# A change to a kernel

A Trainium2 kernel in raw Bass. Each change is traced through the code before it is run; then its result is given, and at the end why.

## The inputs

From the reference program:

~~~python
D_MODEL = 1024
BATCH = 1
SEQ = 256
DEPTH = 2
GRID_W = 64
CTX_LEN = 256
N_MIXERS = 2
N_ATTN_LAYERS = (DEPTH + N_MIXERS - 1) // N_MIXERS
N_RET_LAYERS = DEPTH // N_MIXERS
HEAD_DIM = 64
N_HEADS = D_MODEL // HEAD_DIM
N_KV_HEADS = N_HEADS // 4
GQA_GROUP = N_HEADS // N_KV_HEADS
WINDOW = 128
ATTN_BLOCK = 128
ATTN_PROJ = (N_HEADS + 2 * N_KV_HEADS) * HEAD_DIM
RET_HEADS = D_MODEL // 256
RET_QK_DIM = D_MODEL // RET_HEADS
RET_V_DIM = 2 * D_MODEL // RET_HEADS
RET_VWIDTH = 2 * D_MODEL
RET_CHUNK = 128
RET_PROJ = 2 * D_MODEL + 2 * RET_VWIDTH
D_FF = -(-8 * D_MODEL // (3 * 256)) * 256
ROPE_BASE = 10000.0
EPS = 1e-6
NEG_INF = -1e30
CHUNK = 64
WIN_CHUNKS = WINDOW // CHUNK
BAND = (WIN_CHUNKS + 1) * CHUNK
ATTN_WIDTH = D_MODEL // 2
N_Q_HEADS = ATTN_WIDTH // HEAD_DIM
N_KV_HEADS_2 = N_Q_HEADS // 4
KV_WIDTH = N_KV_HEADS_2 * HEAD_DIM
LRU_WIDTH = D_MODEL
LRU_BLOCKS = 16
LRU_BLOCK = LRU_WIDTH // LRU_BLOCKS
CONV_WIDTH = 4
LRU_C = 8.0
N_MEM = 256
def setup_inputs(seed=0):
    out = dict(first_inputs(seed))
    for name, value in second_inputs(seed + 1).items():
        if name != "x":
            out[name + "_2"] = value
    return out
def setup_inputs(seed=0):
    import zlib
    import numpy as np
    out = dict(_drawn_inputs(seed))
    spreads = {}
    factors = {'norm1_g': 6.348,
     'norm2_g': 5.336,
     'attn_q_norm': 8.0,
     'attn_k_norm': 8.0,
     'attn_sink': 8.0,
     'ret_gn_g': 8.0,
     'gate_bias_2': 3.754,
     'attn_sinks_2': 200.0,
     'lru_ba_2': 64.0,
     'lru_bx_2': 200.0,
     'mem_norm_2': 8.0,
     'ffn1_norm_2': 8.0,
     'w_attn_out_2': 12.498,
     'conv_w_2': 7.709,
     'conv_b_2': 64.0,
     'lru_wa_2': 8.0,
     'lru_wx_2': 24.435,
     'lru_lambda_2': 8.0,
     'ffn2_norm_2': 8.0,
     'w_lru_out_2': 2.852}
    for name, (base, spread) in spreads.items():
        noise = np.random.default_rng([zlib.crc32(name.encode()), seed]).standard_normal(out[name].shape)
        drawn = base * np.exp(spread * noise) if base else spread * noise
        out[name] = jnp.asarray(drawn.astype(out[name].dtype))
    for name, factor in factors.items():
        out[name] = (out[name] * factor).astype(out[name].dtype)
    return out
~~~

## The kernel

This version passes the check below. Parts that the changes do not touch are left out, as marked.

~~~python
from contextlib import ExitStack
import numpy as np
import concourse.bass as bass
from concourse import mybir
F32 = mybir.dt.float32
F32R = mybir.dt.float32r
ALU = mybir.AluOpType
ACT = mybir.ActivationFunctionType
P = 128
D = 1024
DC = D // P
S = 256
FF = 2816
FC = FF // P
COLS = 256
KCH = 4
SLOTS = 4
# ... lines 18 to 21 left out
RH, RQ, RV = 4, 256, 512
# ... lines 23 to 32 left out
        half = axis // 2
# ... lines 34 to 65 left out
class Job:
    def __init__(self, unit_chunks, ends, iters, acts_from=0):
# ... lines 68 to 70 left out
        self.body = len(unit_chunks)
        self.per = len(ends)
        self.unit0 = self.block0 = self.unit_step = self.block_step = 0
        assert self.body % SLOTS == 0 and self.per % 2 == 0
    def unit(self, l, it, p):
        return self.unit0 + p + it * self.body + (l * self.unit_step if self.unit_step else 0)
# ... lines 77 to 82 left out
    def loaded(self, l, it, p):
        return 16 * (self.unit0 // SLOTS + p // SLOTS + 1) + it * (16 * self.body // SLOTS) \
            + (l * (16 * self.unit_step // SLOTS) if self.unit_step else 0)
def columns(k_chunks, n):
    per_block = [KCH] * (k_chunks // KCH) + ([k_chunks % KCH] if k_chunks % KCH else [])
    blocks = 2
    while len(per_block) * blocks % SLOTS:
# ... lines 90 to 93 left out
SECOND = ["gua", "dna", "memk", "memv", "xr", "yr", "q", "kvlru", "gates", "cq", "lru_out", "attn_out",
          "mem_out", "w_out", "gub", "dnb"]
def plan():
    two = lambda n: columns(DC, n)
    jobs = {
# ... lines 99 to 103 left out
        "attn_out": columns(4, D), "lru_out": two(D), "mem_out": columns(4, D), "w_out": two(D),
# ... lines 105 to 107 left out
    for name in FIRST + SECOND:
# ... lines 109 to 111 left out
        u += jobs[name].iters * jobs[name].body
# ... lines 113 to 121 left out
def side_unit(k):
    first = JOBS[SIDE[0]]
    name = SIDE[0] if k < first.body * first.iters else SIDE[1]
    k -= 0 if name == SIDE[0] else first.body * first.iters
    return name, k // JOBS[name].body, k % JOBS[name].body
SIDE_UNITS = sum(JOBS[n].body * JOBS[n].iters for n in SIDE)
# ... lines 128 to 133 left out
        name, it, p = side_unit(k)
# ... lines 135 to 155 left out
def build(nc, a, out, const_at):
    J = JOBS
    st = ExitStack()
    with st:
# ... lines 160 to 163 left out
        raw = sb("raw", [P, SLOTS, KCH, COLS])
        w_hi = sb("w_hi", [P, SLOTS, KCH, COLS], F32R)
        w_lo = sb("w_lo", [P, SLOTS, KCH, COLS], F32R)
        xT = sb("xT", [P, DC, 2 * S])
        h_hi = sb("h_hi", [P, DC, 2 * S], F32R)
        h_lo = sb("h_lo", [P, DC, 2 * S], F32R)
# ... lines 170 to 236 left out
        z_hi = h_hi[:].rearrange("p c (u t) -> p (c u) t", u=2)
        z_lo = h_lo[:].rearrange("p c (u t) -> p (c u) t", u=2)
        acc = st.enter_context(nc.psum_tensor("acc", [P, 2, 2, 512], F32))
        wk = st.enter_context(nc.psum_tensor("wk", [P, 4, 512], F32))
# ... lines 241 to 245 left out
        load = [sem(f"load{k}") for k in range(SLOTS)]
# ... lines 247 to 271 left out
        swp_ok, rot_ok, rope_ok = sem("swp_ok"), sem("rot_ok"), sem("rope_ok")
        dx_in, dx_e, dc_e, d_ok, rs_ok, rp_ok, ro_ok = [sem(k) for k in ("dx_in", "dx_e", "dc_e", "d_ok", "rs_ok", "rp_ok", "ro_ok")]
        dx_a, bn_ok, mv_ok, gs_ok, gr_ok, y_ok, yt_ok, z_ok, zh_ok, z_done = [sem(k) for k in (
            "dx_a", "bn_ok", "mv_ok", "gs_ok", "gr_ok", "y_ok", "yt_ok", "z_ok", "zh_ok", "z_done")]
        cur_ok, conv_ok, xch_ok, xc_ok, zero_ok = [sem(k) for k in ("cur_ok", "conv_ok", "xch_ok", "xc_ok", "zero_ok")]
        e2_ok, cl_ok, mu_ok, gx_ok, b_ok, scan_ok, lru_ok, lruh_ok, lru_done = [sem(k) for k in (
            "e2_ok", "cl_ok", "mu_ok", "gx_ok", "b_ok", "scan_ok", "lru_ok", "lruh_ok", "lru_done")]
        vt_ok, v2_ok, bias_ok = sem("vt_ok"), sem("v2_ok"), sem("bias_ok")
        sum2_ok, mg_ok, mgh_ok, mg_done = [sem(k) for k in ("sum2_ok", "mg_ok", "mgh_ok", "mg_done")]
        soft_ok, pad_ok, z_part = [sem(k) for k in ("soft_ok", "pad_ok", "z_part")]
        fin_t, fin_ok, stored = sem("fin_t"), sem("fin_ok"), sem("stored")
        def const(name):
            o, n = const_at[name]
            return a["shape_constants"][:, o:o + n]
        def chunks(w, k0, nk):
            return w[k0 * P:(k0 + nk) * P, :].rearrange("(k p) n -> p k n", p=P)
        def groups_first():
            gs = []
            for h in range(HEADS):
                for ctx in range(2):
                    half = slice(64 * (h % 2), 64 * (h % 2) + 64)
                    keys = slice(S, 2 * S) if ctx else slice(0, 2 * S)
                    tiles = range(2, 4) if ctx else range(4)
                    gs.append(dict(
                        q=[qk[half, h // 2, ctx * S + r * P:ctx * S + (r + 1) * P] for r in range(2)],
                        k=k_dup[half, h // GROUP, keys], nk=keys.stop - keys.start,
                        mask=[window[:, r, keys] for r in range(2)], sink=sinks[:, h:h + 1], scale=HD ** -0.5,
                        v=[v_tok[:, t, 64 * (h // GROUP):64 * (h // GROUP) + 64] for t in tiles],
                        out=o_ps[h // 2 % 2][half, ctx * S:(ctx + 1) * S], pair=h // 2, last=(h % 2 and ctx),
                        probs=probs, probs_t=probs_t, acc=o_ps[h // 2 % 2][:, 0:2 * S],
                        hi=h_hi[:, h // 2, :], lo=h_lo[:, h // 2, :]))
            return gs
        def groups_window():
            gs = []
            for h in range(WH):
                half = slice(64 * (h % 2), 64 * (h % 2) + 64)
                gs.append(dict(
                    q=[q_2[half, h // 2, r * P:(r + 1) * P] for r in range(2)], k=k_d[half, h // 4, :], nk=S,
                    mask=[bias2[:, h % 2, r * S:(r + 1) * S] for r in range(2)], bias=True, sink=sink_l[:, h:h + 1],
                    scale=HD ** -0.5, v=[v_2[:, t, 64 * (h // 4):64 * (h // 4) + 64] for t in range(2)],
                    out=o_ps[h // 2 % 2][half, 0:S], pair=h // 2, last=h % 2, probs=probs2, probs_t=probs_t2,
                    acc=o_ps[h // 2 % 2][:, 0:S], hi=h_hi[:, h // 2, 0:S], lo=h_lo[:, h // 2, 0:S]))
            return gs
        def groups_memory():
            gs = []
            for h in range(MH):
                gs.append(dict(
                    q=[cq_2[:, h, r * P:(r + 1) * P] for r in range(2)], k=km[:, h, :], nk=S, mask=[nomask[:, :]] * 2,
                    sink=None, scale=P ** -0.5, v=[vm[:, t, P * h:P * h + P] for t in range(2)],
                    out=o_ps[h % 2][:, 0:S], pair=PAIRS_WIN + h, last=True, probs=probs2, probs_t=probs_t2, acc=o_ps[h % 2][:, 0:S],
                    hi=h_hi[:, 4 + h, 0:S], lo=h_lo[:, 4 + h, 0:S]))
            return gs
        def normed_in(n, half):
            return nf if not half else nf_c if isinstance(n, int) else nf_m
        def norm_sums(n, half):
            return wk[:, 2 if half else 3, 0:S]
        def attn_base(which, l):
            if which == "first":
                return 0, 0
            return ITEMS0 + l * (ITEMS_WIN + ITEMS_MEM), PAIRS0 + l * (PAIRS_WIN + PAIRS_MEM)
        T_LAG, N_LAG, O_LAG, H_LAG, L_LAG = 3, 2, 5, 7, 8
        def attn_steps(groups):
            return range(2 * len(groups) - 2 + L_LAG + 1)
# ... lines 335 to 344 stand in the diff
            def stream(name, src, l=None):
                job = J[name]
                def one(it):
                    for p in range(job.body):
                        sp.wait_ge(lo_done, job.unit(l, it, p) + 1)
                        s = src(l, it, p)
                        slot = raw[:, p % SLOTS]
                        dst = slot[:, 0:s.shape[1], :] if s.shape[2] == COLS else \
                            slot[:, 0:2, :].rearrange("p k n -> p (k n)").rearrange("p (c j) -> p c j", j=64)
                        sp.dma_start(dst, s).then_inc(load[p % SLOTS], 16)
                if job.iters == 1:
                    one(0)
                else:
                    with sp.Fori(0, job.iters) as it:
                        one(it)
            def plain(w, k_chunks, col0=0, n=None):
                per = -(-k_chunks // KCH)
                n = n or w.shape[-1]
                def src(l, it, p):
                    m = w if l is None else w[l]
                    b, u = divmod(p, per)
                    blocks = 2
                    while per * blocks % SLOTS:
                        blocks += 2
                    k0 = u * KCH
                    view = chunks(m, k0, min(KCH, k_chunks - k0))[:, :, col0:col0 + n]
                    wide = view[:, :, bass.ts(it, blocks * COLS)]
                    return wide[:, :, b * COLS:(b + 1) * COLS]
                return src
            def gate_up(gate, up):
                def src(l, it, p):
                    b, u = divmod(p, 2)
                    m = (gate, up)[b] if l is None else (gate, up)[b][l]
                    return chunks(m, u * KCH, KCH)[:, :, bass.ts(it, COLS)]
                return src
            sp.dma_start(ident[:, :], const("ident")).then_inc(in_prm0, 16)
            sp.dma_start(prm_rows[0:96, 0, :], a["ada_b"].rearrange("l (r f) -> (l r) f", f=P)).then_inc(in_prm0, 16)
            sp.dma_start(prm_rows[96:104, 0, :], a["c"].rearrange("l (r f) -> (l r) f", f=P)).then_inc(in_prm0, 16)
            sp.dma_start(prm_rows[104:112, 0, :], a["c_ctx"].rearrange("(r f) -> r f", f=P)).then_inc(in_prm0, 16)
            sp.dma_start(prm_rows[112:128, 0, :], a["norm1_g"].rearrange("l (r f) -> (l r) f", f=P)).then_inc(in_prm0, 16)
            stream("ada0a", plain(a["ada_w"][0], DC, 0, 2 * D))
            wqkv = a["attn_w_qkv"][0]
            stream("q0", plain(wqkv, DC, 0, D))
            stream("kv0", plain(wqkv, DC, D, 512))
            stream("ada0b", plain(a["ada_w"][0], DC, 2 * D, 4 * D))
            stream("ada1", plain(a["ada_w"][1], DC))
            stream("wo0", plain(a["attn_w_o"][0], DC))
            stream("gu0", gate_up(a["ffn_w_in"][0][:, 0:FF], a["ffn_w_in"][0][:, FF:2 * FF]))
            stream("dn0", plain(a["ffn_w_out"][0], FC))
            wr = a["ret_w_qkvg"][0]
            stream("rq", plain(wr, DC, 0, D))
            stream("rk", plain(wr, DC, D, D))
            stream("rv", plain(wr, DC, 2 * D, 2 * D))
            stream("rg", plain(wr, DC, 4 * D, 2 * D))
            stream("rwo", plain(a["ret_w_o"][0], 16))
            stream("gu1", gate_up(a["ffn_w_in"][1][:, 0:FF], a["ffn_w_in"][1][:, FF:2 * FF]))
            stream("dn1", plain(a["ffn_w_out"][1], FC))
            with sp.Fori(0, LAYERS2) as l:
                stream("gua", gate_up(a["ffn1_w_gate_2"], a["ffn1_w_up_2"]), l)
                stream("dna", plain(a["ffn1_w_down_2"], FC), l)
                stream("memk", plain(a["w_mem_kv_2"], DC, 0, 512), l)
                stream("memv", plain(a["w_mem_kv_2"], DC, 512, 512), l)
                w_in = a["w_in_2"]
                stream("xr", plain(w_in, DC, 768, D), l)
                stream("yr", plain(w_in, DC, 768 + D, D), l)
                def q_unit(l, it, p):
                    rows_l = w_in.rearrange("l k n -> (l k) n")[bass.ds(l * D + p % 2 * KCH * P, KCH * P), :]
                    return chunks(rows_l, 0, KCH)[:, :, p // 2 * COLS:(p // 2 + 1) * COLS]
                stream("q", q_unit, l)
                def kvlru(l, it, p):
                    if p < 2:
                        return chunks(w_in[l], p * KCH, KCH)[:, :, 512:768]
# ... lines 417 to 420 left out
                stream("lru_out", plain(a["w_lru_out_2"], DC), l)
# ... lines 422 to 431 left out
        def _(pool):
# ... lines 433 to 464 left out
            for n, name in enumerate(("ahead", "behind", "since")):
# ... lines 466 to 471 left out
            with pool.Fori(0, LAYERS2) as l:
                pool.wait_ge(xch_ok, 1 + l)
                pool.tensor_tensor(h_lo[:, :, S:2 * S], XC[:], h_hi[:, :, S:2 * S], ALU.subtract).then_inc(xc_ok, 1)
# ... lines 475 to 477 left out
                for h in range(WH):
                    if h == 2:
# ... lines 480 to 482 left out
                        pool.tensor_tensor(h_lo[:, :, S:2 * S], XC[:], h_hi[:, :, S:2 * S], ALU.subtract).then_inc(lru_done, 1)
# ... lines 484 to 489 left out
        def _(pe):
            def unit_ready(job, l, it, p):
                pe.wait_ge(lo_done, job.unit(l, it, p) + SLOTS + 1)
            def slot_free(job, l, it, b):
                pe.wait_ge(acc_free, job.block(l, it, b) + 1)
            def product(name, l=None, hi=h_hi, lo=h_lo, tok=slice(0, S), rows_of=None, needs=None, normed=None, squared=False):
                job = J[name]
                per = job.body // job.per
                def one(it):
                    for p in range(job.body):
                        b, u = divmod(p, per)
                        if u == 0:
                            slot_free(job, l, it, b)
# ... lines 503 to 505 left out
                        nk, s, last = job.unit_chunks[p], p % SLOTS, u == per - 1
                        tokens_major = rows_of if not callable(rows_of) else rows_of(b)
                        if tokens_major:
                            for n, r in enumerate(tokens_major):
                                packed = len(tokens_major) > 2
                                o = acc[:, b % 2, n // 2, (n % 2) * S:(n % 2) * S + S] if packed else acc[:, b % 2, n, 0:S]
                                for k in range(nk):
                                    x = slice(r * P, (r + 1) * P)
                                    kk = u * KCH + k
                                    for i, (xs, ws) in enumerate(((hi, w_hi), (hi, w_lo), (lo, w_hi))):
                                        mm = pe.matmul(o, xs[:, kk, x], ws[:, s, k, :],
                                                       start=(u == 0 and k == 0 and i == 0 and not (packed and n % 2)),
                                                       stop=(last and k == nk - 1 and i == 2), skip_group_check=packed)
                        else:
                            t = tok if not callable(tok) else tok(b)
                            for cb in range(2):
                                o = acc[:, b % 2, cb, 0:t.stop - t.start]
                                for k in range(nk):
                                    kk = u * KCH + k
                                    if normed is not None and cb == 0 and b == 0:
                                        pe.wait_ge(h_ok, normed + kk + 1)
                                    c = slice(cb * P, (cb + 1) * P)
                                    for i, (ws, xs) in enumerate(((w_hi, hi), (w_hi, lo), (w_lo, hi))):
                                        mm = pe.matmul(o, ws[:, s, k, c], xs[:, kk, t],
                                                       start=(u == 0 and k == 0 and i == 0),
                                                       stop=(last and k == nk - 1 and i == 2))
                        mm.then_inc(units_used, 1)
# ... lines 533 to 543 left out
            def modulation_unit(name, it, p):
                job = J[name]
                b, u = divmod(p, 2)
                if u == 0:
                    slot_free(job, None, it, b)
                unit_ready(job, None, it, p)
                for k in range(KCH):
                    for i, ws in enumerate((w_hi, w_lo)):
                        mm = pe.matmul(acc[0:4, b % 2, 0, 0:S], c_parts[:, u * KCH + k, :], ws[:, p % SLOTS, k, :],
                                       start=(u == 0 and k == 0 and i == 0), stop=(u == 1 and k == KCH - 1 and i == 1))
                mm.then_inc(units_used, 1)
# ... lines 555 to 559 left out
            def sum_squares(name, l, n):
                blocks = J[name].iters * J[name].per
                pe.wait_ge(sqb_ok, squared_before(name, l) + n + 1)
                for c in range(2):
                    mm = pe.matmul(wk[:, 3, 0:S], ones[:, :], sq_of[:, n % 2, c, :], start=(n == 0 and c == 0),
                                   stop=(n == blocks - 1 and c == 1))
                if n == blocks - 1:
                    mm.then_inc(ss_ok, 1)
            def norm(n, half, l=None):
                pe.wait_ge(sq_ok, n + 1 if l is None else 7 + l)
                src, dst = normed_in(n, half), norm_sums(n, half)
                for c in range(DC):
                    mm = pe.matmul(dst, ones[:, :], src[:, c, :], start=(c == 0), stop=(c == DC - 1))
                mm.then_inc(ss_ok, 1)
            def turn_in(src, s, banks):
                pe.wait_ge(s, 32)
                for g in range(4):
# ... lines 577 to 581 left out
                    for c in range(2):
                        for r in range(2):
                            f = r * D + (2 * g + c) * P
                            mm = pe.transpose(dst[:, c, r * P:(r + 1) * P], src[:, f:f + P], ident[:, :])
                    mm.then_inc(turned, 1)
            def attention(which, groups, l=None, beside=None, turns={}):
# ... lines 588 to 590 left out
                for i in attn_steps(groups):
                    if i < len(items):
                        g, r = items[i]
                        G = groups[g]
# ... lines 595 to 598 left out
                    if 0 <= j < len(items):
                        g, r = items[j]
                        G = groups[g]
# ... lines 602 to 604 left out
                        for t in range(G["nk"] // P):
                            mm = pe.transpose(pt_ps[j % 2][:, t * P:(t + 1) * P], G["probs"][:, j % 4, t * P:(t + 1) * P], ident[:, :])
                        for n, (name, c) in enumerate(turns.get(j, [])):
                            mm = turn_chunk(name, c, pt_ps[j % 2][:, S + 2 * n:S + 2 * n + 2])
                        mm.then_inc(t_ok, 1)
                    g = group_at(i, O_LAG, groups)
                    if g is not None:
                        G = groups[g]
# ... lines 613 to 616 left out
                        for t in range(tiles):
                            mm = pe.matmul(G["out"], G["v"][t], G["probs_t"][:, g % 2, t, :], start=(t == 0),
                                           stop=(t == tiles - 1), skip_group_check=True)
                        mm.then_inc(o_ok, 1)
# ... lines 621 to 627 left out
            def turn_parameters(dst, tiles):
                for t in tiles:
                    n = (P, CUR, CUR, PRM3)[t]
                    mm = pe.transpose(dst[:, t * P:t * P + n], prm_rows[0:n, t, :], ident[0:n, 0:n])
                mm.then_inc(prm_t, 1)
            turn_parameters(wk[:, 3], range(1))
            pe.wait_ge(c_lo_ok, 1)
            for it in range(2):
                for p in range(J["ada0a"].body):
# ... lines 637 to 639 left out
            with pe.Fori(2, J["ada0a"].iters) as it:
                for p in range(J["ada0a"].body):
# ... lines 642 to 645 left out
            for c in range(16):
                mm = turn_chunk("ada0a", c, wk[:, 0, 2 * c:2 * c + 2])
            mm.then_inc(ada_sum, 1)
# ... lines 649 to 651 left out
            both = slice(0, 2 * S)
# ... lines 653 to 687 left out
            def scores(h):
                pe.wait_ge(rope_ok, 8)
                for kt in range(4):
                    if h and kt % 2 == 0:
                        pe.wait_ge(rp_ok, 2 * (h - 1) + kt // 2 + 1)
                    for d in range(2):
                        mm = pe.matmul(wk[:, kt // 2, (kt % 2) * S:(kt % 2) * S + S], r_k[:, 2 * h + d, kt * P:(kt + 1) * P],
                                       r_q[:, 2 * h + d, :], start=(d == 0), stop=(d == 1))
                    if kt % 2:
                        mm.then_inc(rs_ok, 1)
            def values(h):
# ... lines 699 to 702 left out
                for r in range(2):
                    if h >= 2:
                        pe.wait_ge(y_ok, 2 * (h - 2) + r + 1)
                    for kt in range(4):
                        mm = pe.matmul(ro_ps[h % 2][r], r_p[:, kt, r * P:(r + 1) * P], r_v[:, kt, RV * h:RV * (h + 1)],
                                       start=(kt == 0), stop=(kt == 3))
                    mm.then_inc(ro_ok, 1)
            def turn_y(h):
                if h:
                    pe.wait_ge(z_ok, h)
                else:
                    pe.wait_ge(acc_free, J["rg"].done())
                for r in range(2):
                    pe.wait_ge(y_ok, 2 * h + r + 1)
                    for c in range(4):
                        o = ry_ps[h][c // 2][:, (c % 2) * S + r * P:(c % 2) * S + (r + 1) * P]
                        mm = pe.transpose(o, r_y[:, r, c * P:(c + 1) * P], ident[:, :])
                mm.then_inc(yt_ok, 1)
            for h in range(RH):
                scores(h)
                values(h)
                if h:
                    turn_y(h - 1)
            turn_y(RH - 1)
            pe.wait_ge(z_ok, RH - 1)
            product("rwo", hi=z_hi, lo=z_lo, needs=lambda u, b: (z_done, u + 1), squared=True)
            turn_in(rows, in_m, [wk[:, 0], wk[:, 1], wk[:, 2], wk[:, 0]])
            product("gu1", normed=8 * 6)
            product("dn1", hi=hid_hi, lo=hid_lo, needs=lambda u, b: (hid_ok, 11 + min(2 * u + 2, 11)), squared=True)
            mem = slice(S, 2 * S)
            with pe.Fori(0, LAYERS2) as l:
                n0 = NORMS1 + l * 4
                product("gua", l, normed=8 * NORMS1 + l * 32)
                norm(n0 + 1, 1, l)
                product("dna", l, hi=hid_hi, lo=hid_lo, needs=lambda u, b: (hid_ok, 22 + min(2 * u + 2, 11) + l * 22), squared=True)
                product("memk", l, tok=mem, needs=lambda u, b: (h_ok, 8 * (NORMS1 + 2) + l * 32))
                product("memv", l, rows_of=range(2, 4))
                product("xr", l, normed=8 * (NORMS1 + 2) + l * 32)
                product("yr", l)
                product("q", l)
                job = J["kvlru"]
                slot_free(job, l, 0, 0)
                slot_free(job, l, 0, 1)
                for p in range(2):
                    unit_ready(job, l, 0, p)
                    for cb in range(2):
                        for k in range(KCH):
                            for i, (ws, xs) in enumerate(((w_hi, h_hi), (w_hi, h_lo), (w_lo, h_hi))):
                                mm = pe.matmul(acc[:, cb, 0, 0:S], ws[:, p, k, cb * P:(cb + 1) * P], xs[:, p * KCH + k, 0:S],
                                               start=(p == 0 and k == 0 and i == 0), stop=(p == 1 and k == KCH - 1 and i == 2))
                    mm.then_inc(units_used, 1)
                pe.wait_ge(xc_ok, 1 + l)
                for p in range(2, 4):
                    unit_ready(job, l, 0, p)
                    wh, wl = w_diag[:, p - 2, 0], w_diag[:, p - 2, 1]
                    for c in range(DC):
                        b = 2 * (p - 1) + c // 4
                        if c % 4 == 0:
                            slot_free(job, l, 0, b)
                        o = acc[:, b % 2, (c % 4) // 2, (c % 2) * S:(c % 2) * S + S]
                        for i, (w, x) in enumerate(((wh, h_hi), (wh, h_lo), (wl, h_hi))):
                            mm = pe.matmul(o, w[:, c * P:(c + 1) * P], x[:, c, mem], start=(i == 0), stop=(i == 2))
                    mm.then_inc(units_used, 1)
                product("gates", l)
                pe.wait_ge(acc_free, J["kvlru"].done(l))
                for r in range(2):
                    mm = pe.transpose(wk[:, 3, r * P:(r + 1) * P], v_T[:, r * P:(r + 1) * P], ident[:, :])
                mm.then_inc(vt_ok, 1)
                product("cq", l)
                pe.wait_ge(acc_free, J["cq"].done(l))
# ... lines 773 to 793 stand in the diff
                product("attn_out", l, needs=lambda u, b: (o_done, pair0 + PAIRS_WIN + (PAIRS_MEM if b else 0)))
                product("mem_out", l, hi=h_hi[:, 4:8, :], lo=h_lo[:, 4:8, :])
                product("w_out", l, tok=mem, needs=lambda u, b: (mg_done, 2 * u + 2 + l * 4), squared=True)
                product("gub", l, normed=8 * (NORMS1 + 3) + l * 32)
                product("dnb", l, hi=hid_hi, lo=hid_lo, needs=lambda u, b: (hid_ok, 33 + min(2 * u + 2, 11) + l * 22), squared=True)
            pe.wait_ge(nf_ok, 8 * (NORM_LAST + 1))
            for r in range(2):
                for c in range(DC):
                    g = 2 * r + c // 4
                    mm = pe.transpose(wk[:, g, (c % 4) * P:(c % 4 + 1) * P] if g < 3 else acc[:, 0, 0, (c % 4) * P:(c % 4 + 1) * P],
                                      nf[:, c, r * P:(r + 1) * P], ident[:, :])
                    if c % 4 == 3:
                        mm.then_inc(fin_t, 1)
        @block.scalar
        def _(act):
            def split(job, l, it, p):
                s, nk = p % SLOTS, job.unit_chunks[p]
                act.wait_ge(load[s], job.loaded(l, it, p))
                act.wait_ge(units_used, job.unit(l, it, p) + 1)
                act.copy(w_hi[:, s, 0:nk, :], raw[:, s, 0:nk, :]).then_inc(hi_done, 1)
            def split_diag(job, l, p):
                act.wait_ge(load[p], job.loaded(l, 0, p))
                act.wait_ge(zero_ok, 1 + l)
                src = raw[:, p, 0:2, :].rearrange("p k n -> p (k n)").rearrange("p (c j) -> p c j", j=64)
                dst = w_diag[:, p - 2, 0].rearrange("p (c j) -> p c j", j=P)
                act.copy(dst[0:64, :, 0:64], src[0:64])
                act.copy(dst[64:128, :, 64:128], src[64:128]).then_inc(hi_done, 1)
            def block_done(job, l, it, b):
                act.wait_ge(units_used, job.unit(l, it, job.ends[b]) + SLOTS + 1)
            def ending(job, e):
                return [b for b in range(job.per) if job.ends[b] == e]
            def step(name, evac, l, it, p):
                job = J[name]
                if name == "kvlru" and p >= 2:
                    split_diag(job, l, p)
                else:
                    split(job, l, it, p)
            def evacuate(name, evac, l, it, e):
                for b in ending(J[name], e):
                    if evac:
                        block_done(J[name], l, it, b)
                        evac(l, it, b)
            def head(name, l=None, prev=None, prev_evac=None):
                for p in range(LAG):
                    step(name, None, l, 0, p)
                    if prev:
                        evacuate(prev, prev_evac, l, J[prev].iters - 1, J[prev].body + p - LAG)
            def rest(name, evac, l=None, table=None, between=()):
                job = J[name]
                if table:
                    act.preload_act_table(table)
                for p in range(LAG, job.body):
                    step(name, evac, l, 0, p)
                    evacuate(name, evac, l, 0, p - LAG)
                def one(it):
                    for p in range(job.body):
                        step(name, evac, l, it, p)
                        if p < LAG:
                            evacuate(name, evac, l, it - 1, job.body + p - LAG)
                        else:
                            evacuate(name, evac, l, it, p - LAG)
                for n, other in enumerate(between):
                    if n:
                        one(n)
                    other()
# ... lines 859 to 862 left out
            def tail(prev, evac, l=None):
                for p in range(LAG):
                    evacuate(prev, evac, l, J[prev].iters - 1, J[prev].body + p - LAG)
            def squares(n, half, x_from):
                t = slice(half * S, half * S + S)
# ... lines 868 to 878 left out
            def deviations(n, half, shift=None, split_out=True, layer=0, between=None):
                t = slice(half * S, half * S + S)
# ... lines 881 to 885 left out
                if split_out:
                    for c in range(DC):
                        act.wait_ge(nf_ok, n * 8 + c + 1)
                        if shift is not None:
                            act.activation(h_hi[:, c, t], src[:, c, :], ACT.Identity, bias=mod[:, layer, shift * 8 + c, half:half + 1])\
                                .then_inc(nh_ok, 1)
                        else:
                            act.copy(h_hi[:, c, t], src[:, c, :]).then_inc(nh_ok, 1)
                        if between:
                            between(c)
            def attention(which, groups, l=None, beside=None, turns={}):
# ... lines 897 to 900 left out
                for i in attn_steps(groups):
                    if beside:
                        beside(i)
                    if i < len(items):
                        g, r = items[i]
                        G = groups[g]
# ... lines 907 to 915 left out
                    if 0 <= j < len(items):
                        g, r = items[j]
                        G = groups[g]
# ... lines 919 to 922 left out
                        for n, (name, c) in enumerate(turns.get(j, [])):
# ... lines 924 to 998 left out
            def gates_e(l, it, b):
                for cb in range(2):
                    col = cur[:, bass.ts(it, 4)][:, 2 * b + cb:2 * b + cb + 1]
                    ins = act.activation(gates[:, bass.ts(it, 4), :][:, 2 * b + cb, :], acc[:, b, cb, 0:S], ACT.Sigmoid, bias=col)
# ... lines 1003 to 1022 left out
            def mem_out(l, it, b):
                act.wait_ge(mg_ok, 1 + b + l * 4)
                act.copy(h_hi[:, 2 * b:2 * b + 2, S:2 * S], gates[:, 2 * b:2 * b + 2, :]).then_inc(mgh_ok, 1)
# ... lines 1026 to 1117 left out
            with act.Fori(0, LAYERS2) as l:
# ... lines 1119 to 1137 left out
                act.copy(h_hi[:, :, S:2 * S], XC[:]).then_inc(xch_ok, 1)
# ... lines 1139 to 1154 left out
                act.copy(h_hi[:, :, S:2 * S], XC[:]).then_inc(lruh_ok, 1)
                rest("cq", cq_e, l)
                head("lru_out", l, "cq", cq_e)
                def recurrence_out(i):
                    for k in range(OUT_UNITS + LAG):
                        it, p = divmod(k, J["lru_out"].body)
                        if k >= LAG and split_step(k) == i:
                            if k < OUT_UNITS:
                                step("lru_out", None, l, it, p)
                            else:
                                step("attn_out", None, l, 0, k - OUT_UNITS)
                attention("second", groups_window() + groups_memory(), l, recurrence_out)
# ... lines 1167 to 1182 left out
        def _(dve):
            def split(job, l, it, p):
                s, nk = p % SLOTS, job.unit_chunks[p]
                dve.wait_ge(hi_done, job.unit(l, it, p) + 1)
                dve.tensor_tensor(w_lo[:, s, 0:nk, :], raw[:, s, 0:nk, :], w_hi[:, s, 0:nk, :], ALU.subtract).then_inc(lo_done, 1)
# ... lines 1188 to 1193 left out
            def block_done(job, l, it, b):
                dve.wait_ge(units_used, job.unit(l, it, job.ends[b]) + SLOTS + 1)
# ... lines 1196 to 1208 left out
            def head(name, l=None, prev=None, prev_evac=None):
                for p in range(LAG):
                    step(name, l, 0, p)
                    if prev:
                        evacuate(prev, prev_evac, l, J[prev].iters - 1, J[prev].body + p - LAG)
            def rest(name, evac, l=None, between=()):
                job = J[name]
                for p in range(LAG, job.body):
                    step(name, l, 0, p)
                    evacuate(name, evac, l, 0, p - LAG)
                def one(it):
                    for p in range(job.body):
                        step(name, l, it, p)
                        if p < LAG:
                            evacuate(name, evac, l, it - 1, job.body + p - LAG)
                        else:
                            evacuate(name, evac, l, it, p - LAG)
                for n, other in enumerate(between):
# ... lines 1227 to 1233 left out
            def tail(prev, evac, l=None):
                for p in range(LAG):
                    evacuate(prev, evac, l, J[prev].iters - 1, J[prev].body + p - LAG)
            def norm(n, half, gain_of, shift=None, split_out=True, layer=0, between=None):
                t = slice(half * S, half * S + S)
# ... lines 1239 to 1244 left out
                def low(c):
                    dve.wait_ge(nh_ok, n * 8 + c + 1)
                    if shift is not None:
                        dve.scalar_tensor_tensor(h_lo[:, c, t], nf_n[:, c, :], mod[:, layer, shift * 8 + c, half:half + 1], h_hi[:, c, t],
                                                 ALU.add, ALU.subtract).then_inc(h_ok, 1)
                    else:
                        dve.tensor_tensor(h_lo[:, c, t], nf_n[:, c, :], h_hi[:, c, t], ALU.subtract).then_inc(h_ok, 1)
# ... lines 1252 to 1259 left out
            def attention(which, groups, l=None, beside=None):
# ... lines 1261 to 1263 left out
                for i in attn_steps(groups):
                    if i < len(items):
                        g, r = items[i]
                        G = groups[g]
# ... lines 1268 to 1298 left out
                    if g is not None and groups[g]["last"]:
                        G = groups[g]
# ... lines 1301 to 1311 left out
            def residual(layer, gate, both, bpi):
                def evac(l, it, b):
                    x = xT[:, bass.ts(it, 2 * bpi), :]
                    for cb in range(2):
                        for half in range(2 if both else 1):
                            t = slice(half * S, half * S + S)
                            col = mod[:, layer, bass.ds(gate * 8 + it * 2 * bpi + 2 * b + cb, 1), half]
                            ins = dve.scalar_tensor_tensor(x[:, 2 * b + cb, t], acc[:, b % 2, cb, t], col, x[:, 2 * b + cb, t],
# ... lines 1320 to 1348 left out
            def branch(i):
                job = J[("attn_out", "lru_out", "mem_out")[i]]
                def evac(l, it, b):
# ... lines 1352 to 1358 left out
                    if i == 2:
# ... lines 1360 to 1363 left out
                        dve.tensor_tensor(h_lo[:, 2 * b:2 * b + 2, S:2 * S], bb(0), h_hi[:, 2 * b:2 * b + 2, S:2 * S],
# ... lines 1365 to 1383 left out
            dve.memset(smx[:], 0.0).then_inc(lo_done, SLOTS)
            dve.memset(snm[:], 0.0).then_inc(units_used, SLOTS)
# ... lines 1386 to 1548 left out
            with dve.Fori(0, LAYERS2) as l:
# ... lines 1550 to 1553 left out
                                .rearrange("p o h -> p (o h)")).then_inc(cur_ok, 1)
                dve.wait_ge(cur_ok, 3 + l * 3)
                def gain_in(col):
                    return lambda c: cur[:, col + c:col + c + 1]
                norm(n0, 0, gain_in(FFN1_N), between=lambda c: step("gua", l, 0, c // 2 - 1) if c in (2, 4, 6) else None)
                rest("gua", gate_up("gua", S, 22), l)
                head("dna", l, "gua", gate_up("gua", S, 22))
                norm(n0 + 1, 1, gain_in(MEM_N))
                rest("dna", residual2(0.5, 2), l)
                head("memk", l, "dna", residual2(0.5, 2))
                dve.memset(w_diag[:].bitcast(F32), 0.0).then_inc(zero_ok, 1)
                rest("memk", None, l)
                head("memv", l, "memk", None)
                norm(n0 + 2, 0, gain_in(MIX_N))
                rest("memv", None, l)
                head("xr", l, "memv", None)
                rest("xr", None, l)
                head("yr", l, "xr", None)
                def conv(w):
                    for c in range(DC):
                        src, tap = XR[:, c, 1 + w:1 + w + S], cur[:, CONV_W + 8 * w + c:CONV_W + 8 * w + c + 1]
                        if w == 0:
                            ins = dve.tensor_scalar(XC[:, c, :], src, tap, cur[:, CONV_B + c:CONV_B + c + 1], ALU.mult, ALU.add)
                        else:
                            dve.wait_ge(conv_ok, 8 * (w - 1) + c + 1 + l * 32)
                            ins = dve.scalar_tensor_tensor(XC[:, c, :], src, tap, XC[:, c, :], ALU.mult, ALU.add)
                        ins.then_inc(conv_ok, 1)
                dve.memset(XR[:, :, 0:4], 0.0).then_inc(pad_ok, 1)
                dve.wait_ge(pad_ok, 1 + l)
                dve.wait_ge(acc_free, J["xr"].done(l))
                conv(0)
                rest("yr", None, l, [lambda: conv(1), lambda: conv(2)])
                head("q", l, "yr", None)
                conv(3)
                rest("q", None, l)
                head("kvlru", l, "q", None)
                rest("kvlru", None, l)
                head("gates", l, "kvlru", None)
                def clamp():
                    dve.wait_ge(e2_ok, 8 + l * 16)
                    dve.tensor_scalar(XR[:, :, 0:S], XR[:, :, 0:S], 1.0, None, ALU.min).then_inc(cl_ok, 1)
                def multiply():
                    dve.wait_ge(mu_ok, 1 + l)
                    dve.memset(XR[:, :, 0:1], 1.0).then_inc(b_ok, 1)
                    dve.wait_ge(b_ok, 1 + l * 2)
                    dve.wait_ge(gx_ok, 1 + l)
                    dve.tensor_tensor(GI[:], GI[:], XR[:, :, 0:S], ALU.mult).then_inc(b_ok, 1)
                def scan():
                    dve.wait_ge(e2_ok, 16 + l * 16)
                    dve.wait_ge(b_ok, 2 + l * 2)
                    for c in range(DC):
                        dve.tensor_tensor_scan(XR[:, c, 0:S], R[:, c, :], GI[:, c, :], 0.0, ALU.mult, ALU.add).then_inc(scan_ok, 1)
                rest("gates", None, l, [lambda: None, clamp, multiply, scan])
                head("cq", l, "gates", None)
                dve.wait_ge(vt_ok, 1 + l)
                dve.tensor_copy(v_2[:].rearrange("p r n -> p (r n)"), wk[:, 3, 0:S]).then_inc(v2_ok, 1)
                rest("cq", None, l)
                head("lru_out", l, "cq", None)
                def recurrence_out(i):
                    for k in range(OUT_UNITS + LAG):
                        it, p = divmod(k, J["lru_out"].body)
                        if k >= LAG and split_step(k) == i:
                            if k < OUT_UNITS:
# ... lines 1617 to 1623 stand in the diff
                rest("attn_out", branch(0), l)
                head("mem_out", l, "attn_out", branch(0))
                rest("mem_out", branch(2), l)
                head("w_out", l, "mem_out", branch(2))
                rest("w_out", residual2(1.0, 2), l)
                head("gub", l, "w_out", residual2(1.0, 2))
                norm(n0 + 3, 0, gain_in(FFN2_N))
                rest("gub", gate_up("gub", S, 33), l)
                head("dnb", l, "gub", gate_up("gub", S, 33))
                rest("dnb", residual2(0.5, 2), l)
                tail("dnb", residual2(0.5, 2), l)
            norm(NORM_LAST, 0, lambda c: prm[:, 3, FINAL_N + c:FINAL_N + c + 1], split_out=False)
            for g in range(4):
                dve.wait_ge(fin_t, g + 1)
                dve.tensor_copy(rows[:, g * 512:(g + 1) * 512], wk[:, g, :] if g < 3 else acc[:, 0, 0, :]).then_inc(fin_ok, 1)
INS = ["x", "c", "ctx", "c_ctx", "ada_w", "ada_b", "norm1_g", "norm2_g", "ffn_w_in", "ffn_w_out", "attn_w_qkv",
       "attn_q_norm", "attn_k_norm", "attn_sink", "attn_w_o", "ret_w_qkvg", "ret_decay_logit", "ret_gn_g", "ret_w_o",
       "mem_2", "ffn1_norm_2", "ffn1_w_gate_2", "ffn1_w_up_2", "ffn1_w_down_2", "mix_norm_2", "w_in_2", "gate_bias_2",
       "attn_sinks_2", "w_attn_out_2", "conv_w_2", "conv_b_2", "lru_wa_2", "lru_ba_2", "lru_wx_2", "lru_bx_2",
       "lru_lambda_2", "w_lru_out_2", "mem_norm_2", "w_mem_kv_2", "w_mem_out_2", "w_out_2", "ffn2_norm_2",
       "ffn2_w_gate_2", "ffn2_w_up_2", "ffn2_w_down_2", "final_norm_2"]
def kernel(**inputs):
    import concourse.bacc as bacc
    from concourse.bass_utils import run_bass_kernel_spmd
    nc = bacc.Bacc("TRN2", target_bir_lowering=False, num_devices=1)
    table, const_at = shape_constants()
    arrays, aps = {}, {}
    for name in INS + ["shape_constants"]:
        data = table if name == "shape_constants" else np.ascontiguousarray(inputs[name])
        arrays[f"in_{name}_dram"] = data
        aps[name] = nc.dram_tensor(f"in_{name}_dram", data.shape, mybir.dt.from_np(data.dtype), kind="ExternalInput").ap()
    out = nc.dram_tensor("out_0_dram", (1, S, D), F32, kind="ExternalOutput").ap()
    build(nc, aps, out, const_at)
    r = run_bass_kernel_spmd(nc, [arrays], core_ids=[0])
    return r.results[0]["out_0_dram"]
~~~

## The check

Each version is built for the chip and then run in the instruction-level simulator with its race detector on. The run must end, and the outputs must be finite and agree with the reference within bounds. A version can fail by a data race, a semaphore race, a deadlock, NaN or inf, wrong values, a read of memory that it has not written, or a refusal by the build. The simulator fills memory that was never written with NaN and refuses most reads of bytes that still belong to an earlier tile.

## Change 1, to the kernel above

~~~diff
--- before.py
+++ after.py
@@ -335,10 +335,8 @@
         def group_at(i, lag, groups):
             return (i - lag) // 2 if (i - lag) % 2 == 0 and 0 <= (i - lag) // 2 < len(groups) else None
         OUT_UNITS = J["lru_out"].body * J["lru_out"].iters
-        def out_step(k):
-            return 4 * k
         def split_step(k):
-            return min(max(out_step(k - SLOTS) + 1, 0), out_step(OUT_UNITS) - 1)
+            return min(max(4 * (k - SLOTS + 1), 0), 4 * OUT_UNITS - 1)
         block = st.enter_context(nc.Block())
         @block.sync
         def _(sp):
@@ -773,21 +771,21 @@
                 pe.wait_ge(lru_done, 1 + l)
                 pe.wait_ge(v2_ok, 1 + l)
                 def recurrence_out(i):
-                    for k in range(OUT_UNITS):
-                        if out_step(k) != i:
-                            continue
-                        job, (it, p) = J["lru_out"], divmod(k, J["lru_out"].body)
-                        b, u = divmod(p, 2)
-                        if u == 0:
-                            slot_free(job, l, it, b)
+                    if i >= 4 * OUT_UNITS:
+                        return
+                    job, (it, p) = J["lru_out"], divmod(i // 4, J["lru_out"].body)
+                    (b, u), (cb, half) = divmod(p, 2), divmod(i % 4, 2)
+                    if i % 8 == 0:
+                        slot_free(job, l, it, b)
+                    if i % 4 == 0:
                         unit_ready(job, l, it, p)
-                        for cb in range(2):
-                            o, c = acc[:, b % 2, 0, cb * S:(cb + 1) * S], slice(cb * P, (cb + 1) * P)
-                            for kc in range(KCH):
-                                for n, (ws, xs) in enumerate(((w_hi, h_hi), (w_hi, h_lo), (w_lo, h_hi))):
-                                    mm = pe.matmul(o, ws[:, p % SLOTS, kc, c], xs[:, u * KCH + kc, mem],
-                                                   start=(u == 0 and cb == 0 and kc == 0 and n == 0),
-                                                   stop=(u == 1 and kc == KCH - 1 and n == 2), skip_group_check=True)
+                    o, c = acc[:, b % 2, 0, cb * S:(cb + 1) * S], slice(cb * P, (cb + 1) * P)
+                    for k in range(half * KCH // 2, (half + 1) * KCH // 2):
+                        for n, (ws, xs) in enumerate(((w_hi, h_hi), (w_hi, h_lo), (w_lo, h_hi))):
+                            mm = pe.matmul(o, ws[:, p % SLOTS, k, c], xs[:, u * KCH + k, mem],
+                                           start=(u == 0 and cb == 0 and k == 0 and n == 0),
+                                           stop=(u == 1 and k == KCH - 1 and n == 2), skip_group_check=True)
+                    if i % 4 == 3:
                         mm.then_inc(units_used, 1)
                 attention("second", groups_window() + groups_memory(), l, recurrence_out)
                 _, pair0 = attn_base("second", l)
@@ -1617,7 +1615,7 @@
                                 step("lru_out", l, it, p)
                             else:
                                 step("attn_out", l, 0, k - OUT_UNITS)
-                        if k < OUT_UNITS and p % 2 and out_step(k) + 1 == i:
+                        if k < OUT_UNITS and p % 2 and min(4 * k + 4, 4 * OUT_UNITS - 1) == i:
                             block_done(J["lru_out"], l, it, p // 2)
                             branch(1)(l, it, p // 2)
                 attention("second", groups_window() + groups_memory(), l, recurrence_out)
~~~

### Trace

1. The diff, hunk by hunk.
 - Helpers: `out_step(k)` goes. `split_step(k)` becomes `min(max(4 * (k - SLOTS + 1), 0), 4 * OUT_UNITS - 1)`. It decides at which attention step ScalarE and VectorE split unit k into `w_hi`/`w_lo`.
 - PE `recurrence_out(i)`: one unit of `lru_out` per four steps, a quarter per step. It touches `acc[:, b % 2, 0, ...]`, `w_hi`, `w_lo`, `h_hi`, `h_lo`, `acc_free`, `lo_done` and `units_used`.
 - VectorE `recurrence_out(i)`: the evacuation of a block moves from step `4k + 1` to `min(4 * k + 4, 4 * OUT_UNITS - 1)`.

2. Sizes. `"lru_out": two(D)` is `columns(8, 1024)`: `per_block = [4, 4]`, `blocks = 2`, four units a trip, a multiple of `SLOTS`. A trip covers 2 * 256 = 512 columns, so there are two trips. `OUT_UNITS` = 4 * 2 = 8, and `4 * OUT_UNITS` = 32. The new PE code needs i = 0..31.

3. Number of steps. `attn_steps` is `range(2 * len(groups) - 2 + L_LAG + 1)` with `L_LAG` = 8. The window groups number `WH`: `h_hi[:, h // 2]` for heads of 64 over a width of 512 (`ATTN_WIDTH`, `N_Q_HEADS` = 8) gives 8. The memory groups write `h_hi[:, 4 + h]`, chunks 4 to 7, and `product("mem_out", ..., hi=h_hi[:, 4:8, :])` reads exactly four, so `MH` = 4. There are 12 groups: 24 - 2 + 8 + 1 = 31 steps, i = 0..30. Cross-check: `group_at(30, 8)` = 11, the last group. Step 31 does not exist. The consequences are followed after the quarters themselves.

4. PE quarters, first trip. i = 0: unit 0, b = 0, u = 0, cb = 0, half = 0, `slot_free`, `unit_ready`, k = 0, 1. i = 1: k = 2, 3. i = 2 and 3: cb = 1; i = 3 increments `units_used`. Unit 1 runs at i = 4..7 with u = 1, and `slot_free` is skipped since 4 % 8 is not 0. Middle: i = 16 gives it = 1, p = 0, block b = 0. The order of cb then chunks equals the old order within a unit.

5. Does splitting a unit between attention matmuls disturb the accumulation? `start` is true only at u = 0, cb = 0, k = 0, n = 0, once per block. By the Trainium skill's PSUM page that clears the written-bits of the whole bank for the quadrants, and cb = 1 in the other 1 KiB of the bank then overwrites and later adds. The bank belongs to the block until it is evacuated. The lines that define `o_ps`, `s_ps`-like banks are left out; the old code already kept block accumulations open across attention steps between units 0 and 1 of a block, so the quarters open no new bank pair. This ordering holds.

6. Splits. `LAG` is 3: the head of "gua" issues steps `c // 2 - 1` = 0, 1, 2. So k = 3..10 are placed by `split_step`: k = 3 at 0, k = 4 at 4, k = 5 at 8, k = 7 at 16, k = 8 at 20, k = 10 at 28. Unit k overwrites the slot of unit k - 4, which PE ends at i = 4(k - 4) + 3, one step before. ScalarE's `act.wait_ge(units_used, job.unit(l, it, p) + 1)` keeps that safe. For k = 10 it needs unit 6, ended at i = 27. PE needs unit 4 at i = 16 and it is split at 4. No cycle arises here.

7. Evacuations. k = 1 at step 8, needing unit 1 (ended at 7); k = 3 at 16, k = 5 at 24; k = 7 at `min(32, 31)` = 31. PE's `slot_free` at i = 16 needs block 0's, at VectorE step 8, and at i = 24 needs block 1's, at step 16. These are fine. The last one asks for step 31, which step 3 showed is never run.

8. Last unit on PE. Unit 7 covers i = 28..31. i = 28, 29 and 30 issue cb = 0 and the first half of cb = 1. The k = 2, 3 matmuls of cb = 1, and `if i % 4 == 3: mm.then_inc(units_used, 1)`, belong to i = 31. So the increment for unit 7 is never issued, and neither is VectorE's `branch(1)` of block 3 with its release of the accumulator. No later printed line makes either up: `product("attn_out", ...)` follows the attention at once.

9. Could the next unit's increment hide the loss? `attn_out` is `columns(4, D)`: one unit per block, four blocks, body 4. Let its first unit be U and first block B. PE's unit p = 0 needs `slot_free` of block B, satisfied by the release of lru_out block 2; its `unit_ready` is satisfied, since it was split at step 20. It increments `units_used` to U + 4, counting the initial `SLOTS`, where U + 5 would be right. ScalarE's split of `attn_out` unit 3 asks for U + 3 + 1 = U + 4, so it does go through on the borrowed increment.

10. The next PE wait is `slot_free` for b = 1: it needs `acc_free` one above what exists, because block 3 of `lru_out` was not released. Only the evacuation of `attn_out` block 0 could supply it. That evacuation first runs `dve.wait_ge(units_used, job.unit(...) + SLOTS + 1)`, which asks for U + 5, while the value is U + 4. The next increment of `units_used` would come from PE's p = 1, behind that very `slot_free`. PE waits for VectorE and VectorE for PE: a closed cycle. It comes in the first layer of the second loop, on every schedule.

11. Does anything else fail before? The slot 3 reads of unit 7 precede the borrowed increment on PE, and the TensorE page of the Trainium skill says matmuls start and complete in program order, so ScalarE's overwrite of `w_hi` slot 3 comes after them. The missing evacuation removes an access rather than adding one, and the unfinished block is never read, so no wrong number reaches an output.

12. Weighing. The quarters, the splits and the first three evacuations are sound. The schedule now needs 32 steps and the attention loops give 31; the last quarter, its increment and the last evacuation vanish. The forecast is a deadlock between PE at `slot_free` and VectorE at `block_done` in `attn_out`, certain rather than possible.

Verdict before the run: it deadlocks (chance of passing: 3 in 100).

### Result

The version deadlocked.

~~~text
DeadlockException: Deadlock detected!
simulate(): machine quiescent with 8 timeline(s) still parked — deadlock:
  Core 0: PE waits for ACT, ACT waits for PE.
  The program has branches, so an instruction said to be still to come may never run.
  Core 0: PE is stuck at I-9027 (RegisterAlu, just before kernel.py:527): acc_free (Sem107) is 203 and must be >= 204. ACT I-12306 (Activation, kernel.py:965) adds 1 on each pass of its loop, and ACT is stuck in that loop at I-13433; 60 more instructions would add to it.
  Core 0: ACT is stuck at I-13433 (TensorCopy, kernel.py:811): units_used (Sem106) is 456 and must be >= 457. PE I-6630 (Matmult, kernel.py:527) adds 1 on each pass of its loop, and PE is stuck in that loop at I-9027; 110 more instructions would add to it.
  Core 0: PL is stuck at I-1860 (TensorTensor, kernel.py:472): xch_ok (Sem185) is 1 and must be >= 2. ACT I-12812 (TensorCopy, kernel.py:1136) adds 1 on each pass of its loop, and ACT is stuck in that loop at I-13433.
  Core 0: DVE is stuck at I-17240 (TensorTensor, kernel.py:1353): units_used (Sem106) is 456 and must be >= 457. PE I-6630 (Matmult, kernel.py:527) adds 1 on each pass of its loop, and PE is stuck in that loop at I-9027; 110 more instructions would add to it.
  Core 0: SP is stuck at I-17853 (FusedRegOps, just before kernel.py:352): lo_done (Sem105) is 460 and must be >= 461. DVE I-15976 (TensorTensor, kernel.py:1185) adds 1 on each pass of its
~~~

## Trying a fix

Steps 3 and 8 to 10 found this: quarter 31 and block 3's evacuation never run. PE's `acc_free` 203 against 204 is that missing release; `units_used` 456 against 457 is step 10's U + 5, stopping DVE and ACT. Step 30 must carry both; the message is cut.

~~~diff
--- before.py
+++ after.py
@@ -336,6 +336,7 @@
             return (i - lag) // 2 if (i - lag) % 2 == 0 and 0 <= (i - lag) // 2 < len(groups) else None
         OUT_UNITS = J["lru_out"].body * J["lru_out"].iters
+        OUT_LAST = 4 * OUT_UNITS - 2
         def split_step(k):
-            return min(max(4 * (k - SLOTS + 1), 0), 4 * OUT_UNITS - 1)
+            return min(max(4 * (k - SLOTS + 1), 0), OUT_LAST)
         block = st.enter_context(nc.Block())
         @block.sync
@@ -771,7 +772,5 @@
                 pe.wait_ge(lru_done, 1 + l)
                 pe.wait_ge(v2_ok, 1 + l)
-                def recurrence_out(i):
-                    if i >= 4 * OUT_UNITS:
-                        return
+                def quarter(i):
                     job, (it, p) = J["lru_out"], divmod(i // 4, J["lru_out"].body)
                     (b, u), (cb, half) = divmod(p, 2), divmod(i % 4, 2)
@@ -788,4 +787,9 @@
                     if i % 4 == 3:
                         mm.then_inc(units_used, 1)
+                def recurrence_out(i):
+                    if i <= OUT_LAST:
+                        quarter(i)
+                    if i == OUT_LAST:
+                        quarter(i + 1)
                 attention("second", groups_window() + groups_memory(), l, recurrence_out)
                 _, pair0 = attn_base("second", l)
@@ -1616,5 +1620,5 @@
                             else:
                                 step("attn_out", l, 0, k - OUT_UNITS)
-                        if k < OUT_UNITS and p % 2 and min(4 * k + 4, 4 * OUT_UNITS - 1) == i:
+                        if k < OUT_UNITS and p % 2 and min(4 * k + 4, OUT_LAST) == i:
                             block_done(J["lru_out"], l, it, p // 2)
                             branch(1)(l, it, p // 2)
~~~

Step 30 exists, so PE issues quarters 30 and 31 there, unit 7 increments `units_used`, and VectorE evacuates block 3. That wait falls in the same step as its producer, but quarters 30 and 31 wait for nothing and the printed attention stages of PE are over by then. No split moves: the largest is at 28. What remains is a fault in left-out attention lines or in the later evacuations, which the deadlock could have hidden; passing is likely. Chance of passing: 90 in 100.

The patched version passed the check.

The pass confirms that PE finishes unit 7 and VectorE evacuates block 3 in step 30; the patched version was not run on a chip. This cures the fault. It gives up one step of the spread: unit 7 takes three steps, its last two quarters together. The new cap in `split_step` never binds, so nothing proves it. `OUT_LAST` is not tied to `attn_steps`; an assertion there would guard the next change of either count.

## Why change 1 failed

The rule that decides is the code's own arithmetic: an action placed at a step happens only if the loop that calls it reaches that step, and a wait for a count that its skipped increment should supply never ends unless another increment supplies that count, as for the wait of ScalarE in step 9. Before the change, unit 7 ran whole at step 28 and its block was evacuated at step 29, both inside steps 0 to 30. A chip would be harmed: the hang page of the Trainium skill lists unsatisfiable semaphore waits as a usual cause of hangs (not run).

The trace in hindsight. The forecast of the trace was right. Steps 3, 8, 9 and 10 decided it and hold. The message also settles that the stop is in the first layer, since Pool waits for `xch_ok` 2 with 1 reached. It pairs PE with ACT where step 12 pairs PE with VectorE; both engines wait for the same count. The patched version's pass bears out that step 30 exists and that the quarters, splits and first three evacuations hid no second fault that the check finds. Step 6 rested on an inferred `LAG`, step 3 on inferred head counts, and step 5 on bank definitions not printed. That `branch(1)` releases `acc_free`, on which steps 8 to 10 and the reading of 203 against 204 rest, is also in left-out lines; the counts in the message agree with it.

To carry over. When work is spread over the steps of a loop that another routine sizes, compare the last step the work needs with the last step the loop runs, on each engine, and follow every increment and release placed in that last step.
